# A change to a kernel

A Trainium2 kernel in raw Bass. Each change is traced through the code before it is run; then its result is given, and at the end why.

## The inputs

From the reference program:

~~~python
D_MODEL = 2048
BATCH = 1
SEQ = 256
DEPTH = 1
BLOCK = 128
N_BRANCH = 4
BRANCH_W = D_MODEL // 4
A_HEADS = 4
A_HD = BRANCH_W // (2 * A_HEADS)
B_WIDTH = BRANCH_W
B_BLOCKS = 8
B_CONV = 4
B_C = 8.0
C_HEADS = 4
C_HD = BRANCH_W // C_HEADS
D_HEADS = 8
D_KV = 2
D_GROUP = D_HEADS // D_KV
D_HD = BRANCH_W // D_HEADS
WINDOW = 128
D_FF = -(-8 * D_MODEL // (3 * 256)) * 256
IN_SIZES = (
    2 * A_HEADS * A_HD, 2 * A_HEADS * A_HD, 2 * A_HEADS * A_HD,
    B_WIDTH, B_WIDTH,
    C_HEADS * C_HD, C_HEADS * C_HD, C_HEADS * C_HD, C_HEADS,
    D_HEADS * D_HD, D_KV * D_HD, D_KV * D_HD,
    N_BRANCH * D_MODEL,
)
IN_COLS = sum(IN_SIZES)
RMS_EPS = 1e-6
NEG_INF = -1e30
HEAD_DIM = 128
N_MEM = 256
GRID_W = 64
DIL_PAIRS = ((128, 1), (512, 4), (2048, 16))
A_HEADS_PER_GROUP = 2
A_HEADS_2 = A_HEADS_PER_GROUP * len(DIL_PAIRS)
A_BLOCK = 64
B_Q_HEADS = 6
B_KV_HEADS = 2
B_QBLOCK = 128
ROPE_THETA = 10000.0
N_BRANCH_2 = 3
REL_BUCKETS = 32
REL_MAX_DIST = 1024
def setup_inputs(seed=0):
    out = dict(first_inputs(seed))
    for name, value in second_inputs(seed + 1).items():
        if name != "x":
            out[name + "_2"] = value
    return out
def setup_inputs(seed=0):
    import zlib
    import numpy as np
    out = dict(_drawn_inputs(seed))
    spreads = {}
    factors = {'b_gate': 8.0,
     'diff_lk1': 3.684,
     'diff_lq2': 3.863,
     'diff_subln': 5.655,
     'lru_ba': 8.0,
     'lru_bx': 8.0,
     'swa_sinks': 8.0,
     'norm_ffn': 3.802,
     'g_mix_2': 5.373,
     'g_qa_2': 8.0,
     'g_ka_2': 8.0,
     'g_qb_2': 8.0,
     'g_kb_2': 8.0,
     'g_mem_2': 8.0,
     'g_qc_2': 8.0,
     'g_kc_2': 8.0,
     'g_ffn_2': 8.0}
    for name, (base, spread) in spreads.items():
        noise = np.random.default_rng([zlib.crc32(name.encode()), seed]).standard_normal(out[name].shape)
        drawn = base * np.exp(spread * noise) if base else spread * noise
        out[name] = jnp.asarray(drawn.astype(out[name].dtype))
    for name, factor in factors.items():
        out[name] = (out[name] * factor).astype(out[name].dtype)
    return out
~~~

## The kernel

This version passes the check below. Parts that the changes do not touch are left out, as marked.

~~~python
import math
from contextlib import ExitStack
import numpy as np
import concourse.bass as bass
from concourse import mybir
F32 = mybir.dt.float32
F32R = mybir.dt.float32r
BF16 = mybir.dt.bfloat16
ALU = mybir.AluOpType
ACT = mybir.ActivationFunctionType
AX = mybir.AxisListType.X
P = 128
SEQ = 256
D = 2048
KT = D // P
BW = 512
NB = D // BW
D_FF = 5632
FF_PARTS = (6, 5)
# ... lines 20 to 24 left out
LAM_INIT = 0.8 - 0.6 * math.exp(0.0)
MASKED = -1e30
# ... lines 27 to 40 stand in the diff
                     Block(f"branch{n}{c}", f"w_branch{n}", c, 0, 4, BW, y)]
    plan += [full(f"out{j}", "w_out", j, "m") for j in range(NB)]
    def ffn(mark, gate, up, down, left):
        blocks, block = [], 0
# ... lines 45 to 61 left out
class Stream:
    def __init__(self):
        self.blocks = stream_plan()
        self.at = {b.label: i for i, b in enumerate(self.blocks)}
        self.chunks, self.halves, self.last_half = [], [], []
        handed = [0, 0]
        for i, b in enumerate(self.blocks):
            b.first, b.n = len(self.halves), b.kn // HALF_KT
            b.done = b.first + b.n
            b.slot = i % 2
            b.before = handed[b.slot]
            handed[b.slot] += b.frees
            b.after = handed[b.slot]
            for k in range(b.k0, b.k0 + b.kn, CHUNK_KT):
                n = min(CHUNK_KT, b.k0 + b.kn - k)
                self.halves += [(len(self.chunks), o, b.cols) for o in range(0, n, HALF_KT)]
                self.chunks.append((b.name, b.b, k, n, b.cols))
                self.last_half.append(len(self.halves) - 1)
    def __getitem__(self, label):
        return self.blocks[self.at[label]]
class Lanes:
    def __init__(self):
        self.movers, self.tasks, self.made, self.took = [], [], {}, []
# ... lines 85 to 104 left out
    def mover(self, name, part):
        self.movers.append([name, part, 0, 0])
# ... lines 107 to 120 left out
class Steps:
    def __init__(self, *names, head=()):
        self.names, self.head = names, head
# ... lines 124 to 150 left out
ROTATE = Steps("lo_a", "lo_b", "lo", "hi_a", "hi_b", "hi")
HEAD_RUNS = {"kc": [("kc", 0, 0, 4)], "qc": [("qc", 0, 0, 4)], "qb": [("qb", 0, 0, 4)],
# ... lines 153 to 158 stand in the diff
    return 2 if left == "y_dil" else 1
def turn_steps(j, left):
    return 2 if j == NB - 1 and left in ("m", "m2", "v", "v2") else 4
def walk(plan, lanes, stream, evacuate, part):
    def mover(name, *args):
        lanes.mover(name, part(name.split(":")[0], *args))
# ... lines 165 to 183 left out
    def residual(blocks, kind, left=None, gain=None):
# ... lines 185 to 191 left out
    def ffn(mark, left, gain):
        block = 0
        for half, n in enumerate(FF_PARTS):
# ... lines 195 to 203 left out
            last = half == len(FF_PARTS) - 1
# ... lines 205 to 211 left out
    for b in range(9):
        if b == 5:
            stream(plan["keep_misc"])
            evacuate("keep_misc", plan["keep_misc"])
            task("diff")
# ... lines 217 to 222 stand in the diff
            task("win")
    task("fox")
    mixing("", 4, ("lru", "diff", "win", "fox"))
# ... lines 226 to 255 left out
class Memory:
    def __init__(self, nc, ctx):
# ... lines 258 to 262 left out
        spot = self.spot
# ... lines 264 to 267 left out
        self.ident, self.diag_mask = self.small("ident", [P]), self.small("diag_mask", [P])
        self.ones, self.junk = self.small("ones", [SEQ]), self.small("junk", [BW], BF16)
# ... lines 270 to 279 left out
        self.left = {}
# ... lines 281 to 296 left out
        self.keep = (self.lxT, self.lgT, self.aqT, self.akT, self.av, self.dqT, self.cqT, self.ckT, self.cv)
        self.prob = [spot(f"prob{i}", r, 32 + 1.5 * i, [384]) for i in range(2)]
        self.probT = [spot(f"probT{i}", r, 35 + 1.5 * i, [384]) for i in range(2)]
# ... lines 300 to 306 stand in the diff
                                          spot("xc", q, 24, [4, SEQ]))
        self.gate = [spot(f"gate{i}", q, 4 * i, [2, BW]) for i in range(2)]
        self.mixed = spot("mixed", q, 8, [2, D])
        self.silu = [spot(f"silu{i}", q, 4 * i, [2, BW]) for i in range(2)]
# ... lines 311 to 321 left out
        self.stage_m = [spot(f"stage_m{i}", q, 44 + 2 * i, [BW]) for i in range(2)]
        self.stage = [spot(f"stage{i}", q, 2 * i, [BW]) for i in range(2)]
        self.turned, self.rope_work = spot("turned", q, 4, [BW]), spot("rope_work", q, 6, [4, 64])
        self.prob2 = [spot(f"prob2_{i}", r, 40 + 2 * i, [2, SEQ]) for i in range(2)]
        self.prob2T = [spot(f"prob2T_{i}", r, 44 + 2 * i, [2, SEQ]) for i in range(2)]
# ... lines 327 to 333 stand in the diff
        self.attn = [small[:, 4 * i:4 * i + 4] for i in range(4)]
        self.lam_col, self.diff_cols = col(1), col(4)
        self.neg_sink, self.sink_exp = col(8), col(4)
        self.squares = {"v": col(8), "u2": col(8), "v2": col(8), "mem": col(8)}
        self.row_scale = {"f1": (col(2), col(2), col(2)), "f2": (col(2), col(2), col(2))}
# ... lines 339 to 346 left out
        self.bank = [ctx.enter_context(nc.psum_tensor(f"misc{i}", [P, BW], F32)) for i in range(4)]
# ... lines 348 to 350 left out
    def spot(self, name, base, kb, shape, dtype=F32):
        return self.nc.alloc_sbuf_tensor_at(name, [P, *shape], dtype, offset=base + int(kb * KB))
# ... lines 353 to 361 left out
    def gain(self, which, k):
        return self.gain12[:, k:k + 1] if which == "12" else self.gains[:, which, k:k + 1]
SEMAPHORES = (
    "ident_landed", "gains_landed", "first_landed", *(f"xT_landed{j}" for j in range(NB)), "consts_landed", "filled", "act_warm",
# ... lines 366 to 372 stand in the diff
    "mem_landed", "mem_squares", "gain12_done", "q_gain_done",
# ... lines 374 to 379 left out
def tile(view, j):
    return view[:, j * P:(j + 1) * P]
def columns_of(view, j):
    return view[:, j * BW:(j + 1) * BW]
def sync_program(e, m, s, plan, dram, out):
    def load_chunk(c):
        name, b, k, n, cols = plan.chunks[c]
        if c >= RAW_SLOTS:
            e.wait_ge(s["w_lo_done"], plan.last_half[c - RAW_SLOTS] + 1)
        e.dma_start(m.raw[:, c % RAW_SLOTS, 0:n * cols], dram[name][b, :, k * cols:(k + n) * cols]).then_inc(
            s[f"raw_landed{c % RAW_SLOTS}"], 16)
    half = HALF_KT * BW
    e.dma_start(m.raw[:, 0, 0:half], dram["w_in"][0, :, 0:half]).then_inc(s["first_landed"], 16)
    e.dma_start(m.raw[:, 0, half:2 * half], dram["w_in"][0, :, half:2 * half]).then_inc(s["raw_landed0"], 16)
# ... lines 394 to 403 left out
    for j in range(NB):
# ... lines 405 to 407 left out
        e.wait_ge(s[f"acc_freed{b.slot}"], b.after)
        e.dma_start(columns_of(out[1], j), columns_of(m.resid[:, 1, :], j)).then_inc(s["tokens_stored"], 16)
    e.wait_ge(s["tokens_stored"], 16 * 2 * NB)
def pool_program(e, m, s, dram):
    scaled = [0]
    def inverse_root(o, squares, n, done):
        scaled[0] += 1
        e.tensor_scalar(o, squares, 1.0 / n, EPS, ALU.mult, ALU.add).then_inc(s["pool_scaled"], 1)
        e.wait_ge(s["pool_scaled"], scaled[0])
# ... lines 417 to 424 left out
    e.memset(m.ones[:, :], 1.0).then_inc(s["filled"], 1)
    e.memset(m.minus_half[:, :], -0.5).then_inc(s["filled"], 1)
    e.wait_ge(s["filled"], 2)
    e.memset(m.table[32:33, :], 1.0).then_inc(s["filled"], 1)
    e.wait_ge(s["filled"], 3)
    e.memset(m.cf_tok[:, :, :], 0.0).then_inc(s["filled"], 1)
    for name, to in (("c_diag_mask", m.diag_mask[:, :]), ("c_dist_a", m.dist_a[:, :]), ("c_dist_d", m.dist_d[:, :]),
# ... lines 432 to 435 left out
        e.dma_start(to, dram[name]).then_inc(s["consts_landed"], 16)
# ... lines 437 to 453 left out
    def final_row(j):
        e.dma_start(m.final_row[j % 2][:, :],
                    dram["norm_final"][0:1, j * BW:(j + 1) * BW].partition_broadcast(P)).then_inc(
# ... lines 457 to 482 left out
    for i in range(4):
# ... lines 484 to 486 left out
        for g in range(3):
            rows = dram["scratch_bias"][2 * g + hh]
# ... lines 489 to 491 left out
def tensor_program(e, m, s, plan):
    lanes = Lanes()
    ready, seen = {}, {}
    bank_free = [None] * 4
    turn = {"tile": 0, "task": 0, "hi": 0, "moved": 0}
    head_ready = {}
    def need(pair):
        sem, value = pair
        if seen.get(sem, 0) < value:
            seen[sem] = value
            e.wait_ge(s[sem], value)
    def freed(b):
        return (f"acc_freed{b.slot}", b.after)
    def task_bank():
        i = 2 + turn["task"] % 2
        turn["task"] += 1
        if bank_free[i]:
            need(bank_free[i])
        return i, m.bank[i]
    def tile_bank():
        i = turn["tile"] % 2
        turn["tile"] += 1
        if bank_free[i]:
            need(bank_free[i])
        return i, m.bank[i]
# ... lines 517 to 522 stand in the diff
    def stream(b):
        if b.before:
            need((f"acc_freed{b.slot}", b.before))
        v = m.acc[b.slot]
        left_hi, left_lo = m.left[b.left]
        for j in range(b.n):
# ... lines 529 to 531 left out
            for i in range(HALF_KT):
                kt = HALF_KT * j + i
                first, last = kt == 0, kt == b.kn - 1
                lanes.until(b.left, kt)
# ... lines 536 to 553 stand in the diff
        pass
    def moved(left, j):
        yield turn_steps(j, left)
        turn["moved"] += 1
        tiles = range(4 * j, 4 * j + 4)
        lanes.wrote(left, tiles)
        for k in tiles:
            ready[left, k] = ("moved_lo", turn["moved"])
        yield
    def x_move(j):
        for k in range(CHUNK_KT * j, CHUNK_KT * (j + 1)):
            ready["u", k] = ("u_lo", k + 1)
# ... lines 566 to 578 stand in the diff
            i, bank = task_bank()
            need(("consts_landed", 16 * 11))
# ... lines 581 to 591 left out
    def paired_scores(o, q, k, done):
        for qt, (a, b) in enumerate(SPANS):
            for n in range(2):
                rows = slice(64 * n, 64 * n + 64)
                mm = matmul(o[n][:, a:b], q[rows, qt * P:(qt + 1) * P], k[rows, 0:b - a], qt == 0)
        mm.then_inc(s[done], 1)
    def banded_scores(o, q, k, done, extra=None):
        for qt, (a, b) in enumerate(SPANS):
            mm = matmul(o[:, a:b], q[:, qt * P:(qt + 1) * P], k[:, 0:b - a], qt == 0, extra is None)
            if extra:
                mm = extra(o[:, a:b], qt)
        mm.then_inc(s[done], 1)
# ... lines 604 to 606 left out
        return matmul(o[:, P:SEQ], v[:, 1, vs], pT[:, 2 * P:3 * P], False, True)
    def diff():
# ... lines 609 to 616 stand in the diff
            yield 4
            i, bank = task_bank()
            need(("diff_dve", DIFF_DVE("p", h)))
            transposes(bank, [tile(m.prob[0], n) for n in range(3)], "diff_pe")
            bank_free[i] = ("diff_dve", DIFF_DVE("copy", h))
# ... lines 622 to 637 left out
    def win():
        i, bank = task_bank()
        need(freed(plan["keep_misc"]))
        transposes(bank, [m.dk_tok[:, 0, :], m.dk_tok[:, 1, :]], "win_pe")
        bank_free[i] = ("win_dve", WIN_DVE("dk"))
        yield
# ... lines 644 to 650 stand in the diff
            yield 4
            for kv in range(2):
# ... lines 653 to 659 left out
            for kv in range(2):
                rows = slice(64 * kv, 64 * kv + 64)
                mm = banded_av(bank[rows, :], m.dv, m.probT[kv], rows)
            mm.then_inc(s["win_pe"], 1)
            bank_free[i] = ready["y_win", j] = ("win_dve", WIN_DVE("y_lo", j))
            lanes.wrote("y_win", [j])
            yield
# ... lines 667 to 672 stand in the diff
        bank_free[i] = ("fox_dve", FOX_DVE("f"))
        yield 3 + 4 + 1 + 1 + 2
# ... lines 675 to 682 stand in the diff
                matmul(o, m.q_sums[0:36, h, qt * P:(qt + 1) * P], m.k_sums[0:36, h, 0:n], False, False)
                return matmul(o[:, n - P:n], m.ident[:, :], m.diag_mask[:, :], False, True)
            banded_scores(bank, m.cqT[:, h, :], m.ckT[:, h, :], "fox_pe", extra)
            bank_free[i] = ("fox_act", FOX_ACT("exp", h))
# ... lines 687 to 699 left out
    def gate_tanh(b, q):
# ... lines 701 to 751 left out
    def dense(name, n_heads, group, norms):
        while lanes.active(norms):
            yield
        kind, v = ("qc", m.vc) if name == "cross" else ("qb", m.vb)
        keys = {"qc": "kc", "qb": "kb"}[kind]
        values = plan["mem1" if name == "cross" else "in2_3"]
        for h in range(n_heads):
# ... lines 759 to 763 left out
            for qt in range(2):
                mm = matmul(bank[:, qt * SEQ:(qt + 1) * SEQ], m.dest[kind][:, h, qt * P:(qt + 1) * P],
                            m.dest[keys][:, kv, :], qt == 0)
            mm.then_inc(s[f"{name}_pe"], 1)
# ... lines 768 to 784 left out
    def dil():
# ... lines 786 to 788 left out
        for n in range(4):
# ... lines 790 to 810 left out
            for a in range(6):
                g, st = divmod(a, 2)
                mm = matmul(bank[:, 0:P], m.va[:, st, (2 * g + hh) * P:(2 * g + hh + 1) * P],
                            m.probdT[n % 2][:, g, st, :], a == 0, a == 5)
            mm.then_inc(s["dil_pe"], 1)
            yield
# ... lines 817 to 823 stand in the diff
    walk(plan, lanes, stream, evacuate, lambda name, *args: work[name](*args))
    return lanes.took
def scalar_program(e, m, s, plan, dram):
    lanes = Lanes()
    turn = {"turned": 0, "moved": 0, "split": 0, "junk": None, "head_squares": 0}
    def activate(o, a, func, **kw):
        return e.activation(o, a, func, **kw)
    def scaled(o, a, scale):
        return e.activation(o, a, ACT.Copy, scale=scale)
# ... lines 833 to 837 left out
    def split_ahead(h):
        while turn["split"] < min(h + min(AHEAD, h + 1) + 1, len(plan.halves)):
            n = turn["split"]
            c, o, cols = plan.halves[n]
# ... lines 842 to 845 left out
            if n >= PART_SLOTS:
                e.wait_ge(s["half_read"], n - PART_SLOTS + 1)
            e.activation(m.w_hi[:, n % PART_SLOTS, 0:HALF_KT * cols],
                         m.raw[:, c % RAW_SLOTS, o * cols:(o + HALF_KT) * cols], ACT.Copy).then_inc(s["w_hi_done"], 1)
            turn["split"] += 1
# ... lines 851 to 857 stand in the diff
            branch = plan[f"branch0{q - 2}"]
            e.wait_ge(s[f"acc_freed{branch.slot}"], branch.after)
# ... lines 860 to 863 left out
    def stream(b):
        if b.name == "w_gates":
            bias_in(b, b.b)
        for j in range(b.n):
            split_ahead(b.first + j)
            for i in range(HALF_KT):
                lanes.until(b.left, HALF_KT * j + i)
            lanes.step()
# ... lines 872 to 882 stand in the diff
            for t in range(2):
                scaled(m.dk_tok[:, t, :], v[:, t, 0:P], m.r_mix[:, t:t + 1])
                scaled(m.cf_tok[:, t, 0:4], v[:, t, P:P + 4], m.r_mix[:, t:t + 1])
                scaled(m.cf_tok[:, t, 32:36], v[:, t, P:P + 4], m.r_mix[:, t:t + 1])
                i = scaled(m.dv[:, t, :], v[:, t, P + 4:2 * P + 4], m.r_mix[:, t:t + 1])
            i.then_inc(freed, 1)
        elif kind == "scaled_gate":
            q = more[0]
            e.wait_ge(s["half_read"], b.done)
# ... lines 892 to 895 left out
            elif q >= 2:
                branch = plan[f"branch20{q - 2}"]
                e.wait_ge(s[f"acc_freed{branch.slot}"], branch.after)
            gate = m.gate[q % 2]
            activate(gate[:, 0, :], v[:, 0, :], ACT.Tanh, scale=m.half_r12[:, 0:1])
            activate(gate[:, 1, :], v[:, 1, :], ACT.Tanh, scale=m.half_r12[:, 1:2]).then_inc(freed, 1)
        elif kind == "ffn_gate":
            mark, i = more
            half_r = m.row_scale[mark][1]
            e.wait_ge(s["half_read"], b.done)
            if i == 0:
                e.wait_ge(s["ffn_scales"], 2 if mark == "f1" else 4)
            e.wait_ge(s["moved_lo"], turn["moved"])
            sig = m.silu[i % 2]
            activate(sig[:, 0, :], v[:, 0, :], ACT.Tanh, scale=half_r[:, 0:1])
            activate(sig[:, 1, :], v[:, 1, :], ACT.Tanh, scale=half_r[:, 1:2]).then_inc(s["ffn_tanh"], 1)
        elif kind == "heads":
            name = more[0]
            row_scale = m.r_mem if name == "mem0" else m.r12
            e.wait_ge(s["half_read"], b.done)
# ... lines 916 to 922 left out
            i.then_inc(freed, 1)
        elif kind == "values":
# ... lines 925 to 928 left out
            e.wait_ge(s["half_read"], b.done)
# ... lines 930 to 932 left out
            i.then_inc(freed, 1)
    def moved(left, j, turned, gain=None):
        yield turn_steps(j, left)
        turn["moved"] += 1
        hi = m.left[left][0]
        e.wait_ge(s["moved_turned"], turn["moved"])
        if gain is None:
            i = activate(hi[:, 4 * j:4 * j + 4, :], turned[:, :, :], ACT.Copy)
        else:
            for k in range(4 * j, 4 * j + 4):
                i = scaled(hi[:, k, :], turned[:, k - 4 * j, :], m.gain(gain, k))
        i.then_inc(s["moved_hi"], 1)
        lanes.wrote(left, range(4 * j, 4 * j + 4))
        yield
    def task_bank():
        turn["bank"] = turn.get("bank", -1) + 1
        return m.bank[2 + turn["bank"] % 2]
    def x_move(j):
# ... lines 951 to 953 left out
        for k in range(CHUNK_KT * j, CHUNK_KT * (j + 1)):
            scaled(m.left["u"][0][:, k, :], m.xT[:, k, :], m.gain(0, k)).then_inc(s["u_hi"], 1)
            lanes.wrote("u", [k])
        yield
    def rows():
        yield
        for j in range(NB):
            yield
            for t in range(2):
# ... lines 963 to 972 stand in the diff
        yield 1 + 4 + 1 + 4 + 1
# ... lines 974 to 985 left out
        activate(m.work[:, :, :], m.decay[:, :, :], ACT.Exp).then_inc(s["lru_act"], 1)
        yield
        activate(m.work2[:, :, :], m.decay[:, :, :], ACT.Tanh, scale=0.5).then_inc(s["lru_act"], 1)
# ... lines 989 to 993 left out
        activate(m.work[:, :, :], m.work[:, :, :], ACT.Sqrt).then_inc(s["lru_act"], 1)
        yield 3
        e.wait_ge(s["lru_dve"], LRU_DVE("cube3"))
        activate(m.work2[:, :, :], m.work2[:, :, :], ACT.Tanh, scale=math.sqrt(2 / math.pi)).then_inc(s["lru_act"], 1)
        yield 7
        e.wait_ge(s["lru_dve"], LRU_DVE("y"))
        activate(m.left["y_lru"][0][:, :, :], m.work[:, :, :], ACT.Copy).then_inc(s["lru_act"], 1)
# ... lines 1001 to 1010 left out
    def diff():
# ... lines 1012 to 1014 left out
        for h in range(4):
# ... lines 1016 to 1029 left out
            scaled(m.y_tok[h % 2][:, :, :], bank[:, 0:SEQ].rearrange("p (a b) -> p a b", a=2), 1.0).then_inc(
# ... lines 1031 to 1034 left out
            scaled(m.left["y_diff"][0][:, h, :], bank[:, 0:SEQ], m.diff_cols[:, 0:1]).then_inc(s["diff_act"], 1)
            lanes.wrote("y_diff", [h])
            yield
    def win():
# ... lines 1039 to 1063 left out
    def fox():
# ... lines 1065 to 1085 left out
    def gate_tanh(b, q):
# ... lines 1087 to 1106 left out
    def memory():
        for j in range(NB):
            yield 4
            e.wait_ge(s["mem_landed"], 48 * (j + 1))
            for k in range(CHUNK_KT * j, CHUNK_KT * (j + 1)):
                scaled(m.left["mem"][0][:, k, :], m.memT[:, k - CHUNK_KT * j, :], m.gain(5, k)).then_inc(s["mem_hi"], 1)
# ... lines 1113 to 1121 left out
    def table():
        yield 4
        for g in range(3):
# ... lines 1125 to 1128 left out
            scaled(m.bias_rows[0:2, :], bank[0:2, :], 1.0).then_inc(s["bias_rows_copied"], 1)
# ... lines 1130 to 1139 left out
    def heads(name, b):
# ... lines 1141 to 1146 left out
        def turn_heads(t):
            bank = m.bank[turn["turned"] % 2]
            turn["turned"] += 1
            e.wait_ge(s["tile_turned"], turn["turned"])
# ... lines 1151 to 1157 left out
        e.wait_ge(s[f"acc_freed{b.slot}"], b.after)
# ... lines 1159 to 1165 left out
    def dense(name, n_heads, group, norms):
        while lanes.active(norms):
            yield
        for h in range(n_heads):
# ... lines 1170 to 1186 left out
            scaled(pT[:, :, :], bank[:, :].rearrange("p (a b) -> p a b", a=2), 1.0).then_inc(s[f"{name}_act"], 1)
# ... lines 1188 to 1194 left out
    def dil():
# ... lines 1196 to 1198 left out
        for n in range(4):
            hh, qt = divmod(n, 2)
            flat = m.probd[n % 2][:, :, :].rearrange("p a b -> p (a b)")
            turned = m.probdT[n % 2][:, :, :, :].rearrange("p a b c -> p (a b c)")
# ... lines 1203 to 1210 left out
            for half in range(2):
                bank = task_bank()
                e.wait_ge(s["dil_pe"], DIL_PE(f"turn{half}", n))
                scaled(turned[:, 384 * half:384 * (half + 1)], bank[:, 0:384], 1.0).then_inc(s["dil_act"], 1)
# ... lines 1215 to 1222 left out
    e.dma_start(m.xT[:, 0:CHUNK_KT, :], dram["xT"][:, 0:CHUNK_KT, :]).then_inc(s["xT_landed0"], 16)
    e.dma_start(m.ident[:, :], dram["c_ident"]).then_inc(s["ident_landed"], 16)
# ... lines 1225 to 1231 stand in the diff
    walk(plan, lanes, stream, evacuate, lambda name, *args: work[name](*args))
    return lanes.took
def vector_program(e, m, s, plan):
# ... lines 1235 to 1238 left out
    def ts(o, a, s1, op0, s2=None, op1=None):
        return e.tensor_scalar(o, a, s1, None, op0) if op1 is None else e.tensor_scalar(o, a, s1, s2, op0, op1)
    def stt(o, a, c, b, op0, op1):
        return e.scalar_tensor_tensor(o, a, c, b, op0, op1)
    def split_ahead(h):
        while turn["split"] < min(h + min(AHEAD, h + 1) + 1, len(plan.halves)):
            n = turn["split"]
            c, o, cols = plan.halves[n]
            hi, lo = m.w_hi[:, n % PART_SLOTS, 0:HALF_KT * cols], m.w_lo[:, n % PART_SLOTS, 0:HALF_KT * cols]
            e.wait_ge(s["w_hi_done"], n + 1)
            tt(lo, m.raw[:, c % RAW_SLOTS, o * cols:(o + HALF_KT) * cols], hi.bitcast(F32), ALU.subtract).then_inc(
                s["w_lo_done"], 1)
            turn["split"] += 1
    def stream(b):
        for j in range(b.n):
            split_ahead(b.first + j)
            for i in range(HALF_KT):
                lanes.until(b.left, HALF_KT * j + i)
            lanes.step()
# ... lines 1258 to 1274 stand in the diff
            e.wait_ge(s["half_read"], b.done)
            stt(gate[:, 1, :], v[:, 1, :], m.r_mix[:, 1:2], gate[:, 0, :], ALU.mult, ALU.add)
            stt(gate[:, 0, :], v[:, 0, :], m.r_mix[:, 0:1], gate[:, 0, :], ALU.mult, ALU.add).then_inc(freed, 1)
        elif kind == "branch":
# ... lines 1279 to 1281 left out
            if mark:
                gate_block = plan[f"gate2{n}{c}"]
                e.wait_ge(s[f"acc_freed{gate_block.slot}"], gate_block.after)
            else:
                e.wait_ge(s["gate_tanh"], q + 1)
            e.wait_ge(s["half_read"], b.done)
# ... lines 1288 to 1290 left out
            i.then_inc(freed, 1)
            if n:
                e.wait_ge(freed, b.after)
# ... lines 1294 to 1296 left out
        elif kind in ("out", "down", "out_tokens"):
            j = more[0]
            e.wait_ge(s["half_read"], b.done)
# ... lines 1300 to 1307 left out
            i.then_inc(freed, 1)
        elif kind == "ffn_gate":
# ... lines 1310 to 1313 left out
            stt(sig[:, 1, :], sig[:, 1, :], 1.0, v[:, 1, :], ALU.add, ALU.mult).then_inc(freed, 1)
        elif kind == "ffn_up":
            gate_block, mark, i = more
            sig, half_r2 = m.silu[i % 2], m.row_scale[mark][2]
            e.wait_ge(s[f"acc_freed{gate_block.slot}"], gate_block.after)
            if i == 0:
                e.wait_ge(s["ffn_scales"], 2 if mark == "f1" else 4)
# ... lines 1321 to 1337 stand in the diff
        if gain is None:
            tiles = slice(4 * j, 4 * j + 4)
            i = tt(lo[:, tiles, :], turned[:, :, :], hi[:, tiles, :].bitcast(F32), ALU.subtract)
        else:
            for k in range(4 * j, 4 * j + 4):
                i = stt(lo[:, k, :], turned[:, k - 4 * j, :], m.gain(gain, k), hi[:, k, :].bitcast(F32), ALU.mult,
                        ALU.subtract)
        i.then_inc(s["moved_lo"], 1)
        lanes.wrote(left, range(4 * j, 4 * j + 4))
        yield
    def task_bank():
        turn["bank"] += 1
        return m.bank[2 + (turn["bank"] - 1) % 2]
# ... lines 1351 to 1355 left out
    def take_low(left, source, gain, k, hi_done, lo_done):
        hi, lo = m.left[left]
        e.wait_ge(s[hi_done], k + 1)
        stt(lo[:, k, :], source, m.gain(gain, k), hi[:, k, :].bitcast(F32), ALU.mult, ALU.subtract).then_inc(
            s[lo_done], 1)
        lanes.wrote(left, [k])
    def x_move(j):
# ... lines 1363 to 1365 left out
    def rows():
        yield 6
# ... lines 1368 to 1379 stand in the diff
            i.then_inc(s[done], 1)
            steps[0] += 1
            return steps[0]
        n = after(ts(v2, a, 2.0, ALU.add))
# ... lines 1384 to 1402 left out
    def lru():
        done, at = s["lru_dve"], LRU_DVE
        e.wait_ge(s["consts_landed"], 16 * 11)
        ts(m.half_bias[:, 0:4], m.lru_cols[:, 5, :], 0.5, ALU.mult).then_inc(done, 1)
        ts(m.half_bias[:, 4:8], m.lru_cols[:, 6, :], 0.5, ALU.mult).then_inc(done, 1)
        ts(m.neg, m.lru_cols[:, 7, :], -1.0, ALU.mult).then_inc(done, 1)
# ... lines 1409 to 1412 left out
        yield from log1p(m.soft, m.soft_e, m.soft_s, m.soft_s2, "lru_dve", at("e"))
        ts(m.neg, m.neg, 0.0, ALU.max).then_inc(done, 1)
        e.wait_ge(done, at("floor"))
        tt(m.soft, m.soft, m.neg, ALU.add).then_inc(done, 1)
# ... lines 1417 to 1423 stand in the diff
            for back in (1, 2, 3):
                e.wait_ge(done, at(f"conv{f}{back - 1}"))
                stt(m.xc[:, f, back:], m.lxT[:, f, 0:SEQ - back], m.lru_cols[:, 3 - back, f:f + 1],
# ... lines 1427 to 1438 left out
        stt(m.drive[:, :, :], m.drive[:, :, :], 1.0, m.xc[:, :, :], ALU.add, ALU.mult).then_inc(done, 1)
        yield 2
        e.wait_ge(s["lru_act"], LRU_ACT("tanh_half"))
        stt(m.work[:, :, :], m.work[:, :, :], 1.0, m.work2[:, :, :], ALU.add, ALU.mult).then_inc(done, 1)
        yield 2
        e.wait_ge(s["lru_act"], LRU_ACT("tanh"))
        ts(m.decay[:, :, :], m.work[:, :, :], 1.0, ALU.add).then_inc(done, 1)
        yield
        e.wait_ge(done, at("decay"))
        tt(m.work[:, :, :], m.decay[:, :, :], m.decay[:, :, :], ALU.mult).then_inc(done, 1)
        yield
        e.wait_ge(done, at("decay2"))
        stt(m.work[:, :, :], m.work[:, :, :], 1.0, m.work2[:, :, :], ALU.add, ALU.mult).then_inc(done, 1)
        yield
# ... lines 1453 to 1459 stand in the diff
        ts(m.work2[:, :, :], m.work2[:, :, :], 0.044715, ALU.mult, 1.0, ALU.add).then_inc(done, 1)
# ... lines 1461 to 1465 left out
        tt(m.drive[:, :, :], m.drive[:, :, :], m.work[:, :, :], ALU.mult).then_inc(done, 1)
        yield
        e.wait_ge(done, at("drive"))
        ts(m.drive[:, :, :], m.drive[:, :, :], 0.5, ALU.mult).then_inc(done, 1)
# ... lines 1470 to 1478 left out
        stt(m.lgT[:, :, :], m.work2[:, :, :], 1.0, m.lgT[:, :, :], ALU.add, ALU.mult).then_inc(done, 1)
        yield
        e.wait_ge(done, at("gelu"))
        stt(m.work[:, :, :], m.work[:, :, :], 0.5, m.lgT[:, :, :], ALU.mult, ALU.mult).then_inc(done, 1)
# ... lines 1483 to 1485 left out
        tt(lo[:, :, :], m.work[:, :, :], hi[:, :, :].bitcast(F32), ALU.subtract).then_inc(done, 1)
# ... lines 1487 to 1492 left out
    def diff():
        done, at = s["diff_dve"], DIFF_DVE
        lam, gain = m.attn[3], m.diff_cols
# ... lines 1496 to 1503 left out
        ts(m.lam_col, lam[:, 2:3], -LAM_INIT, ALU.add).then_inc(done, 1)
        ts(gain[:, 0:1], m.subln_col[:, :], 1.0 - LAM_INIT, ALU.mult).then_inc(done, 1)
        yield
        for h in range(4):
# ... lines 1508 to 1510 left out
            for n in range(2):
                stt(m.prob[n][:, :], m.dist_a[:, :], -slope, banks[n][:, 0:384], ALU.mult, ALU.add).then_inc(done, 1)
# ... lines 1513 to 1522 left out
            ts(r1, r1, m.lam_col, ALU.mult).then_inc(done, 1)
# ... lines 1524 to 1552 left out
    def win():
        done, at = s["win_dve"], WIN_DVE
        ts(m.neg_sink, m.sink_rows[:, :], -1.0, ALU.mult).then_inc(done, 1)
        bank = task_bank()
# ... lines 1557 to 1559 left out
        for j in range(4):
            banks = [task_bank(), task_bank()]
            e.wait_ge(s["win_pe"], WIN_PE("scores", j))
            for kv in range(2):
                slope = 2.0 ** (-8.0 * (4 * kv + j + 1) / 8)
                stt(m.prob[kv][:, :], m.dist_d[:, :], -slope, banks[kv][:, 0:384], ALU.mult, ALU.add).then_inc(done, 1)
# ... lines 1566 to 1568 left out
            for kv in range(2):
                negmax, n = m.attn[kv][:, 0:2], 4 * kv + j
                e.wait_ge(done, at(f"max{kv}", j))
                ts(negmax, negmax, m.neg_sink[:, n:n + 1], ALU.min).then_inc(done, 1)
# ... lines 1573 to 1593 left out
    def fox():
        done, at = s["fox_dve"], FOX_DVE
        rows = slice(0, 36)
        f, exp_f, v, v2 = (m.k_sums[rows, i, :] for i in range(4))
        log, neg = m.q_sums[rows, 0, :], m.q_sums[rows, 1, :]
        bank = task_bank()
# ... lines 1600 to 1646 left out
    def gate_tanh(b, q):
# ... lines 1648 to 1659 left out
    def ffn_rows(mark):
        r, half_r, half_r2 = m.row_scale[mark]
        left, first = ("v", 0) if mark == "f1" else ("v2", 2)
# ... lines 1663 to 1687 left out
    def norm():
# ... lines 1689 to 1706 left out
        ts(m.half_r12, m.r12, 0.5, ALU.mult).then_inc(s["normed"], 1)
    def heads(name, b):
        rotary = name in ("qb", "kb")
        n = 2 * HEADS.index(name)
        def scale(t):
# ... lines 1712 to 1720 left out
        def rotate(t):
# ... lines 1722 to 1726 left out
            x0, x1, work = pairs[:, :, :, 0], pairs[:, :, :, 1], m.rope_work[:, :, :]
# ... lines 1728 to 1730 left out
            tt(work, x1, sin, ALU.mult).then_inc(done, 1)
            e.wait_ge(done, at("lo_b", k))
            tt(outs[:, :, :, 0], outs[:, :, :, 0], work, ALU.subtract).then_inc(done, 1)
# ... lines 1734 to 1736 left out
            tt(work, x1, cos, ALU.mult).then_inc(done, 1)
            e.wait_ge(done, at("hi_b", k))
            tt(outs[:, :, :, 1], outs[:, :, :, 1], work, ALU.add).then_inc(done, 1)
# ... lines 1740 to 1760 left out
        done = s[f"{name}_dve"]
# ... lines 1762 to 1780 left out
    def dil():
# ... lines 1782 to 1784 left out
        done, at = s["dil_dve"], DIL_DVE
        for n in range(4):
# ... lines 1787 to 1801 left out
            ts(flat, flat, stat[:, 2:3], ALU.mult).then_inc(done, 1)
# ... lines 1803 to 1809 left out
            o = slice(qt * P, (qt + 1) * P)
            e.wait_ge(s["dil_act"], DIL_ACT("y_hi", n))
# ... lines 1812 to 1818 stand in the diff
    walk(plan, lanes, stream, evacuate, lambda name, *args: work[name](*args))
    return lanes.took
def build(nc, dram, out):
    plan = Stream()
    with ExitStack() as ctx:
# ... lines 1824 to 1836 left out
        block = ctx.enter_context(nc.Block())
# ... lines 1838 to 1849 left out
def constants():
    pos = np.arange(P, dtype=np.float32)
    diff = pos[:, None] - pos[None, :]
# ... lines 1853 to 1904 left out
    for to, of in (("xT", i["x"]), ("memT", i["mem_2"])):
# ... lines 1906 to 1939 left out
def kernel(**inputs):
# ... lines 1941 to 1944 left out
    dram = {n: nc.dram_tensor(f"in_{n}", v.shape, mybir.dt.from_np(v.dtype), kind="ExternalInput").ap()
            for n, v in arrays.items()}
    dram["scratch_bias"] = nc.dram_tensor("scratch_bias", (6, P, BW), F32, kind="Internal").ap()
    dram["scratch_rows"] = nc.dram_tensor("scratch_rows", (6, BW), F32, kind="Internal").ap()
# ... lines 1949 to 1952 left out
~~~

## The check

Each version is built for the chip and then run in the instruction-level simulator with its race detector on. The run must end, and the outputs must be finite and agree with the reference within bounds. A version can fail by a data race, a semaphore race, a deadlock, NaN or inf, wrong values, a read of memory that it has not written, or a refusal by the build. The simulator fills memory that was never written with NaN and refuses most reads of bytes that still belong to an earlier tile. The race detector takes semaphore waits and drains, with what follows from them, as order. Queue order serves between TensorE's matmuls and transposes, except in the row-tile case below; on another engine it does not order a compute instruction's write after an earlier compute instruction's read, whatever the distance. It also counts as data races, when nothing orders them, two engines on one PSUM bank and 32-partition quadrant, reads included; two matmuls from different row tiles of one tiling mode into one bank and quadrant; and two Pool instructions in which different Q7 cores both read or both write the same 16 partitions, the cores being counted from each operand's start partition. A wait on an engine's compute instruction covers its earlier compute instructions. Most reads of SBUF or PSUM bytes last written under another tensor's name are refused, padding included.

## Change 1, to the kernel above

~~~diff
--- before.py
+++ after.py
@@ -27,14 +27,14 @@
 KB = 1024
 SPANS = ((0, P), (P, 3 * P))
 class Block:
-    def __init__(self, label, name, b, k0, kn, cols, left, fm=0, frees=1):
+    def __init__(self, label, name, b, k0, kn, cols, left, frees=1):
         self.label, self.name, self.b, self.k0, self.kn, self.cols = label, name, b, k0, kn, cols
-        self.left, self.fm, self.frees = left, fm, frees
+        self.left, self.frees = left, frees
 def stream_plan():
     full = lambda label, name, b, left, **kw: Block(label, name, b, 0, KT, BW, left, **kw)
-    plan = [full(f"keep{b}", "w_in", b, "u", fm=0 if b == 4 else 4) for b in range(5)]
+    plan = [full(f"keep{b}", "w_in", b, "u") for b in range(5)]
     plan += [Block("keep_misc", "w_in_misc", 0, 0, KT, P + 4 + P, "u")]
-    plan += [full(f"keep{b}", "w_in", b, "u", fm=0 if b == 8 else 4) for b in range(5, 9)]
+    plan += [full(f"keep{b}", "w_in", b, "u") for b in range(5, 9)]
     for n, y in enumerate(("y_lru", "y_diff", "y_win", "y_fox")):
         for c in range(NB):
             plan += [full(f"gate{n}{c}", "w_gates", n * NB + c, "u"),
@@ -153,6 +153,7 @@
              "kb": [("qb", 4, 0, 2), ("kb", 0, 2, 4)], "a0": [("qa", 0, 0, 4)],
              "a1": [("qa", 4, 0, 2), ("ka", 0, 2, 4)], "a2": [("ka", 2, 0, 4)]}
 HEADS = tuple(HEAD_RUNS)
+KEEP_TURNED = (0, 1, 2, 3, 5, 6, 7)
 BLOCK_HEADS = {"mem0": "kc", "in2_0": "qc", "in2_1": "qb", "in2_2": "kb", "in2_5": "a0", "in2_6": "a1",
                "in2_7": "a2"}
 def parts_of(left):
@@ -217,6 +218,8 @@
         stream(plan[f"keep{b}"])
         lanes.finish("rows")
         evacuate("keep", plan[f"keep{b}"], b)
+        if b in KEEP_TURNED:
+            mover(f"keep_turn:{b}", plan[f"keep{b}"], b)
         if b == 1:
             task("lru")
         if b == 5:
@@ -300,7 +303,7 @@
         self.y_tok = [spot(f"y_tok{i}", r, 38 + i, [2, P]) for i in range(2)]
         self.lam_vec = spot("lam_vec", r, 36.75, [4, 64])
         self.q_sums, self.k_sums = spot("q_sums", r, 0, [4, SEQ]), spot("k_sums", r, 4, [4, SEQ])
-        self.diag_r, self.r_rows = spot("diag_r", q, 0, [2, P]), spot("r_rows", q, 1, [SEQ])
+        self.keep_tok = spot("keep_tok", q, 0, [2, BW])
         self.gate_w, self.decay, self.drive = (spot("lru_gate_w", q, 4, [8, P]), spot("decay", q, 8, [4, SEQ]),
                                                spot("drive", q, 12, [4, SEQ]))
         self.work, self.work2, self.xc = (spot("lru_work", q, 16, [4, SEQ]), spot("lru_work2", q, 20, [4, SEQ]),
@@ -327,7 +330,7 @@
         self.probd = [spot(f"probd{i}", r, 28 + 3 * i, [3, SEQ]) for i in range(2)]
         self.probdT = [spot(f"probdT{i}", r, 34 + 3 * i, [3, 2, P]) for i in range(2)]
         col = self.columns
-        self.squares_x, self.r_mix = col(8), col(2)
+        self.squares_x, self.r_mix, self.r_q64, self.r_q128 = col(8), col(2), col(2), col(2)
         self.half_bias, self.soft, self.soft_e, self.soft_s, self.soft_s2, self.neg = (
             col(8), col(4), col(4), col(4), col(4), col(4))
         small = col(16)
@@ -366,7 +369,7 @@
     *(f"x_landed{t}{j}" for t in range(2) for j in range(NB)), *(f"raw_landed{i}" for i in range(RAW_SLOTS)),
     "w_hi_done", "w_lo_done", "half_read", "acc_freed0", "acc_freed1",
     "u_hi", "u_lo", "mem_hi", "mem_lo", "tile_turned", "tile_hi", "moved_turned", "moved_hi", "moved_lo", "row_total", "row_root", "pool_scaled",
-    "x_squares", "diag_done", "rows_summed", "rows_copied", "cf_copied",
+    "x_squares", "q_scales", "keep_turned",
     "lru_dve", "lru_pe", "lru_act", "lam_landed", "diff_pe", "diff_dve", "diff_act", "diff_squares", "diff_root",
     "win_pe", "win_dve", "win_act", "fox_pe", "fox_dve", "fox_act",
     "bias_landed0", "bias_landed1", "gate_tanh", "mixed_added", "ffn_tanh", "ffn_scales", "v_squares", "u2_squares", "v2_squares",
@@ -517,6 +520,7 @@
     def matmul(o, w, x, start=True, stop=True):
         return e.matmul(o, w, x, start=start, stop=stop, skip_group_check=True)
     def transposes(o, tiles, done):
+        need(("ident_landed", 16))
         for i, a in enumerate(tiles):
             t = e.transpose(o[:, i * P:(i + 1) * P], a, m.ident[:, :])
         t.then_inc(s[done], 1)
@@ -536,18 +540,11 @@
                 need(ready[b.left, kt])
                 whi, wlo = hi[:, i * b.cols:(i + 1) * b.cols], lo[:, i * b.cols:(i + 1) * b.cols]
                 lhi, llo = left_hi[:, kt, :], left_lo[:, kt, :]
-                for f in range(b.fm):
-                    o = v[:, f // 2, (f % 2) * SEQ:(f % 2 + 1) * SEQ]
-                    mm = matmul(o, tile(whi, f), lhi, first and f % 2 == 0, last)
-                    mm = matmul(o, tile(whi, f), llo, False, last)
-                    mm = matmul(o, tile(wlo, f), lhi, False, last)
-                done = b.fm * P
-                for t in range(2 if done < b.cols else 0):
-                    o = v[:, t, 0:b.cols] if not done else v[:, 1, t * (b.cols - done):(t + 1) * (b.cols - done)]
-                    clears = first and (not done or t == 0)
-                    mm = matmul(o, tile(lhi, t), whi[:, done:b.cols], clears, last)
-                    mm = matmul(o, tile(lhi, t), wlo[:, done:b.cols], False, last)
-                    mm = matmul(o, tile(llo, t), whi[:, done:b.cols], False, last)
+                for t in range(2):
+                    o = v[:, t, 0:b.cols]
+                    mm = matmul(o, tile(lhi, t), whi, first, last)
+                    mm = matmul(o, tile(lhi, t), wlo, False, last)
+                    mm = matmul(o, tile(llo, t), whi, False, last)
             mm.then_inc(s["half_read"], 1)
             lanes.step()
     def evacuate(kind, b, *more):
@@ -566,13 +563,11 @@
             lanes.wrote("u", [k])
         yield
     def rows():
-        yield 8
-        i, bank = task_bank()
-        need(("diag_done", 1))
-        need(("filled", 1))
-        matmul(bank[:, 0:P], m.ones[:, 0:P], m.diag_r[:, 0, :], True)
-        matmul(bank[:, P:2 * P], m.ones[:, 0:P], m.diag_r[:, 1, :], False).then_inc(s["rows_summed"], 1)
-        bank_free[i] = ("rows_copied", 1)
+        yield 7
+    def keep_turn(block, b):
+        yield 4
+    def turned(b):
+        return ("keep_turned", KEEP_TURNED.index(b) + 1)
     def lru():
         yield 1 + 4 + 1 + 4 + 1
         for n in range(4):
@@ -609,8 +604,8 @@
         yield
         for h in range(4):
             banks = [task_bank(), task_bank()]
-            need(freed(plan["keep2"]))
-            need(freed(plan["keep3"]))
+            need(turned(2))
+            need(turned(3))
             paired_scores([bank for _, bank in banks], m.aqT[:, h, :], m.akT[:, h, :], "diff_pe")
             for n in range(2):
                 bank_free[banks[n][0]] = ("diff_dve", DIFF_DVE(f"logits{n}", h))
@@ -644,7 +639,7 @@
         for j in range(4):
             banks = [task_bank(), task_bank()]
             need(("win_dve", WIN_DVE("dk")))
-            need(freed(plan["keep5"]))
+            need(turned(5))
             paired_scores([bank for _, bank in banks], m.dqT[:, j, :], m.dkT, "win_pe")
             for kv in range(2):
                 bank_free[banks[kv][0]] = ("win_dve", WIN_DVE(f"logits{kv}", j))
@@ -667,6 +662,7 @@
     def fox():
         i, bank = task_bank()
         need(freed(plan["keep_misc"]))
+        need(("ident_landed", 16))
         for t in range(2):
             tr = e.transpose(bank[0:36, t * P:(t + 1) * P], m.cf_tok[:, t, :], m.ident[:, :])
         tr.then_inc(s["fox_pe"], 1)
@@ -675,8 +671,8 @@
         for h in range(4):
             i, bank = task_bank()
             need(("consts_landed", 16 * 11))
-            need(freed(plan["keep6"]))
-            need(freed(plan["keep7"]))
+            need(turned(6))
+            need(turned(7))
             need(("fox_dve", FOX_DVE("terms")))
             def extra(o, qt, h=h):
                 n = P * (qt + 1)
@@ -817,7 +813,7 @@
             bank_free[i] = ready["y_dil", hh] = ("dil_dve", DIL_DVE("y_lo", n))
             lanes.wrote("y_dil", [hh])
             yield
-    work = {"x_move": x_move, "rows": rows, "lru": lru, "diff": diff, "win": win, "fox": fox, "gate_tanh": gate_tanh,
+    work = {"x_move": x_move, "rows": rows, "keep_turn": keep_turn, "lru": lru, "diff": diff, "win": win, "fox": fox, "gate_tanh": gate_tanh,
             "mixed_move": mixed_move, "row_squares": row_squares, "resid_move": resid_move, "ffn_rows": ffn_rows,
             "hidden_move": hidden_move, "memory": memory, "final_rows": final_rows, "table": table, "norm": norm,
             "heads": heads, "dense": dense, "dil": dil}
@@ -851,7 +847,7 @@
     def bias_in(b, q):
         assert not lanes.active("lru")
         if q == 0:
-            e.wait_ge(s[f"acc_freed{plan['keep7'].slot}"], plan["keep7"].after)
+            e.wait_ge(s["keep_turned"], len(KEEP_TURNED))
         elif q == 1:
             e.wait_ge(s["lru_dve"], LRU_DVE("y_lo"))
         elif q < 2 + NB:
@@ -872,11 +868,19 @@
     def evacuate(kind, b, *more):
         v = m.acc[b.slot]
         freed = s[f"acc_freed{b.slot}"]
-        if kind == "keep" and not b.fm:
+        if kind == "keep":
+            n = more[0]
+            to, scale = m.keep[n], {2: m.r_q64, 5: m.r_q64, 6: m.r_q128}.get(n, m.r_mix)
             e.wait_ge(s["half_read"], b.done)
             e.wait_ge(s["row_root"], 1)
-            scaled(m.keep[more[0]][:, 0, :], v[:, 0, :], m.r_mix[:, 0:1])
-            scaled(m.keep[more[0]][:, 1, :], v[:, 1, :], m.r_mix[:, 1:2]).then_inc(freed, 1)
+            if n in KEEP_TURNED:
+                to = m.keep_tok
+                if n:
+                    e.wait_ge(s["keep_turned"], KEEP_TURNED.index(n))
+            if n == 2:
+                e.wait_ge(s["q_scales"], 1)
+            scaled(to[:, 0, :], v[:, 0, :], scale[:, 0:1])
+            scaled(to[:, 1, :], v[:, 1, :], scale[:, 1:2]).then_inc(freed, 1)
         elif kind == "keep_misc":
             e.wait_ge(s["half_read"], b.done)
             e.wait_ge(s["filled"], 4)
@@ -963,10 +967,9 @@
                 e.wait_ge(s[f"x_landed{t}{j}"], 16)
                 square_sum(columns_of(m.resid[:, t, :], j), m.squares_x[:, NB * t + j:NB * t + j + 1],
                            "x_squares", 2 * j + t + 1)
-        yield 3
-        bank = task_bank()
-        e.wait_ge(s["rows_summed"], 1)
-        scaled(m.r_rows[:, :], bank[:, 0:SEQ], 1.0).then_inc(s["rows_copied"], 1)
+        yield 2
+    def keep_turn(block, b):
+        yield 4
     def lru():
         e.wait_ge(s["lru_dve"], LRU_DVE("e"))
         activate(m.soft_e, m.soft_e, ACT.Exp).then_inc(s["lru_act"], 1)
@@ -1225,7 +1228,7 @@
     e.wait_ge(s["filled"], 2)
     scaled(m.junk[:, 0:16], m.minus_half[:, :], 1.0).then_inc(s["act_warm"], 1)
     turn["junk"] = ("act_warm", 1)
-    work = {"x_move": x_move, "rows": rows, "lru": lru, "diff": diff, "win": win, "fox": fox, "gate_tanh": gate_tanh,
+    work = {"x_move": x_move, "rows": rows, "keep_turn": keep_turn, "lru": lru, "diff": diff, "win": win, "fox": fox, "gate_tanh": gate_tanh,
             "mixed_move": mixed_move, "row_squares": row_squares, "resid_move": resid_move, "ffn_rows": ffn_rows,
             "hidden_move": hidden_move, "memory": memory, "final_rows": final_rows, "table": table, "norm": norm,
             "heads": heads, "dense": dense, "dil": dil}
@@ -1258,17 +1261,7 @@
     def evacuate(kind, b, *more):
         v = m.acc[b.slot]
         freed = s[f"acc_freed{b.slot}"]
-        if kind == "keep" and b.fm:
-            to = m.keep[more[0]]
-            scale = {2: 64 ** -0.5, 5: 64 ** -0.5, 6: 128 ** -0.5}.get(more[0], 1.0)
-            rows = m.r_rows[:, :].unsqueeze(1).to_broadcast([P, 2, SEQ])
-            if more[0] == 0:
-                e.wait_ge(s["rows_copied"], 1)
-            e.wait_ge(s["half_read"], b.done)
-            stt(to[:, 0:2, :], v[:, 0, :].rearrange("p (a b) -> p a b", a=2), scale, rows, ALU.mult, ALU.mult)
-            stt(to[:, 2:4, :], v[:, 1, :].rearrange("p (a b) -> p a b", a=2), scale, rows, ALU.mult,
-                ALU.mult).then_inc(freed, 1)
-        elif kind == "biased_gate":
+        if kind == "biased_gate":
             q = more[0]
             gate = m.gate[q % 2]
             e.wait_ge(s[f"bias_landed{q % 2}"], 16 * (q // 2 + 1))
@@ -1321,17 +1314,18 @@
             e.wait_ge(s["half_read"], b.done)
             stt(sig[:, 0, :], sig[:, 0, :], half_r2[:, 0:1], v[:, 0, :], ALU.mult, ALU.mult)
             stt(sig[:, 1, :], sig[:, 1, :], half_r2[:, 1:2], v[:, 1, :], ALU.mult, ALU.mult).then_inc(freed, 1)
-    def moved(left, j, tokens, turned, gain=None):
+    def turn_squares(tokens, turned, steps, done):
         squares = tokens.rearrange("p t (m n b) -> p t m n b", m=4, n=4)
         to = turned[:, :, :].rearrange("p m (t i b) -> p t m i b", t=2, i=4)
-        per_step = 16 // turn_steps(j, left)
         for n in range(16):
             i, f = divmod(n, 4)
             mm = e.transpose(to[32 * f:32 * f + 32, :, :, i, :], squares[32 * i:32 * i + 32, :, :, f, :])
             if n == 15:
-                mm.then_inc(s["moved_turned"], 1)
-            if (n + 1) % per_step == 0:
+                mm.then_inc(s[done], 1)
+            if (n + 1) % (16 // steps) == 0:
                 yield
+    def moved(left, j, tokens, turned, gain=None):
+        yield from turn_squares(tokens, turned, turn_steps(j, left), "moved_turned")
         turn["moved"] += 1
         hi, lo = m.left[left]
         e.wait_ge(s["moved_hi"], turn["moved"])
@@ -1368,12 +1362,11 @@
         row_total(m.squares_x, "x_squares", 8)
         yield
         e.wait_ge(s["row_root"], 1)
-        e.wait_ge(s["ident_landed"], 16)
-        for t in range(2):
-            i = ts(m.diag_r[:, t, :], m.ident[:, :], m.r_mix[:, t:t + 1], ALU.mult)
-        i.then_inc(s["diag_done"], 1)
-        yield
-        task_bank()
+        ts(m.r_q64, m.r_mix, 64 ** -0.5, ALU.mult)
+        ts(m.r_q128, m.r_mix, 128 ** -0.5, ALU.mult).then_inc(s["q_scales"], 1)
+    def keep_turn(block, b):
+        e.wait_ge(s[f"acc_freed{block.slot}"], block.after)
+        yield from turn_squares(m.keep_tok[:, :, :], m.keep[b], 4, "keep_turned")
     def log1p(o, a, v, v2, done, n):
         steps = [n]
         def after(i):
@@ -1417,7 +1410,7 @@
         e.wait_ge(done, at("soft"))
         ts(m.soft, m.soft, -4.0, ALU.mult).then_inc(done, 1)
         yield
-        e.wait_ge(s[f"acc_freed{plan['keep0'].slot}"], plan["keep0"].after)
+        e.wait_ge(s["keep_turned"], KEEP_TURNED.index(0) + 1)
         for f in range(4):
             ts(m.xc[:, f, :], m.lxT[:, f, :], m.lru_cols[:, 3, f:f + 1], ALU.mult, m.lru_cols[:, 4, f:f + 1],
                ALU.add).then_inc(done, 1)
@@ -1453,7 +1446,7 @@
         e.wait_ge(done, at("loss"))
         ts(m.work[:, :, :], m.work[:, :, :], -1.0, ALU.mult, 2.0 ** -100, ALU.max).then_inc(done, 1)
         yield
-        e.wait_ge(s[f"acc_freed{plan['keep1'].slot}"], plan["keep1"].after)
+        e.wait_ge(s["keep_turned"], KEEP_TURNED.index(1) + 1)
         tt(m.work2[:, :, :], m.lgT[:, :, :], m.lgT[:, :, :], ALU.mult).then_inc(done, 1)
         yield
         e.wait_ge(done, at("cube1"))
@@ -1812,7 +1805,7 @@
             tt(lo[:, hh, o], bank[:, 0:P], hi[:, hh, o].bitcast(F32), ALU.subtract).then_inc(done, 1)
             lanes.wrote("y_dil", [hh])
             yield
-    work = {"x_move": x_move, "rows": rows, "lru": lru, "diff": diff, "win": win, "fox": fox, "gate_tanh": gate_tanh,
+    work = {"x_move": x_move, "rows": rows, "keep_turn": keep_turn, "lru": lru, "diff": diff, "win": win, "fox": fox, "gate_tanh": gate_tanh,
             "mixed_move": mixed_move, "row_squares": row_squares, "resid_move": resid_move, "ffn_rows": ffn_rows,
             "hidden_move": hidden_move, "memory": memory, "final_rows": final_rows, "table": table, "norm": norm,
             "heads": heads, "dense": dense, "dil": dil}
~~~

### Trace

1. Hunks in order.
   - `Block` loses `fm`; the `keep` blocks become plain full blocks.
   - `KEEP_TURNED = (0, 1, 2, 3, 5, 6, 7)`; `walk` adds a mover `keep_turn:{b}` after each such evacuation.
   - `diag_r` and `r_rows` (q + 0 and q + 1 KiB) give way to `keep_tok` `[2, BW]` at q + 0.
   - Columns `r_q64`, `r_q128` are new. Semaphores `diag_done`, `rows_summed`, `rows_copied`, `cf_copied` go; `q_scales`, `keep_turned` come.
   - TensorE: `ident_landed` waits, one matmul form, `rows` only yields, users wait `turned(b)`.
   - ScalarE: evacuates every keep block; `bias_in` waits `keep_turned` at 7.
   - VectorE: `turn_squares` split out of `moved`, `keep_turn` added, `rows` writes the q scales, and the lru waits move to `keep_turned`.

2. Matmul form. Each `kt` now issues three matmuls per `t` into `v[:, t, 0:512]`, which is 2048 bytes, one bank per `t`. `start` is `first` only for the first matmul of each `t`. With `kt == 0`, t = 0 clears its bank and t = 1 clears the other, so neither clears a partial sum of its neighbour. `keep_misc`, with 260 columns, follows the same path.

3. Does the output still mean the same? Formerly tile f gave features on partitions and tokens along the row. Now `keep_tok[p, t, feature]` holds token 128t + p. `turn_squares` reads `squares[32i:32i+32, :, :, f, :]`, shape [32, 2, 4, 32], for tokens 128t + 32i + a and features 128m + 32f + b. It writes `to[32f:32f+32, :, :, i, :]`, partitions 32f + b, row m, token 128t + 32i + a. That is the old layout. The Trainium skill's page "VectorE: DVE Perf Modes" says that this transpose works on independent 32x32 blocks, and the sixteen calls place the blocks themselves.

4. Scaling. The token is now the partition during evacuation, so `r_mix[:, t:t+1]` is the right per-partition scale. Keep 2 and 5 take `r_q64`, keep 6 takes `r_q128`, matching the old factors. VectorE writes both after `row_root` 1; the second carries `q_scales`, and a wait on it covers the first. ScalarE waits `q_scales` 1 at n = 2, which also holds for 5 and 6. The two instructions come in the last resume of `rows`, and `lanes.finish("rows")` puts them before keep0's evacuation.

5. Step counts of `rows`. TensorE yields 7; ScalarE yields 1 + 4 + 2 = 7; VectorE yields 6 + 1 = 7. Before, all gave 8. Each engine lost exactly one `task_bank()` call, so banks 2 and 3 alternate alike on all three. `keep_turn` yields 4 on TensorE and ScalarE, and on VectorE at n = 3, 7, 11, 15.

6. Reuse of `keep_tok`. `acc_freed` values are keep0 slot 0 at 1, keep1 slot 1 at 1, keep2 slot 0 at 2, keep3 slot 1 at 2, keep4 slot 0 at 3, misc slot 1 at 3, keep5 slot 0 at 4, keep6 slot 1 at 4, keep7 slot 0 at 5. VectorE waits for `block.after` before reading. The increment sits on the second activation and covers the first.
   - n = 0 has no earlier reader.
   - n = 1 waits `keep_turned` 1, n = 2 waits 2, n = 3 waits 3.
   - n = 5 waits index 4, which is keep3's turn; keep4 goes straight to `m.keep[4]`.
   - n = 7 waits 6.
   So each overwrite follows the last read of the old contents.

7. Can ScalarE at keep1 wait for a turn that VectorE cannot reach? VectorE issues keep0's turns within `lanes.step()` calls of keep1's stream, needing about four resumes. CHUNK_KT = 4 follows from `NB` moves covering 16 tiles; HALF_KT is unprinted, but two halves per chunk would give 8 steps. The turns wait only for keep0's evacuation, which ScalarE issued before keep1's stream. The next turns repeat this. Keep7's turns fall in keep8's stream, before ScalarE's `bias_in` of the first gate waits for 7. The body of `Lanes` is left out.

8. VectorE waiting on itself: lru waits `keep_turned` 1 before `xc`. The task is added after keep1's evacuation, and keep0's turn had to be issued during keep1. The wait for 2 comes after the decay chain, far beyond four steps. Both increments precede their waits in program order.

9. TensorE users. `turned(2)` = 3, `turned(3)` = 4, `turned(5)` = 5, `turned(6)` = 6, `turned(7)` = 7. Could `win` ask for 5 while VectorE's win waits for its scores ahead of keep5's last turn? `diff` is queued earlier and takes many steps for its four heads; if tasks run in turn, win begins long after. The deciding queue code is omitted, so this remains a small risk.

10. Removed waits. `diag_done` had carried `ident_landed` to TensorE. Now `transposes` asks for 16 itself, and fox asks before its own `e.transpose`; its later `m.ident` matmul follows. `filled` 1 had covered `m.ones`; TensorE's `consts_landed` 176 comes from Pool DMAs issued after Pool waited `filled` 3, so the memset is ordered for work after that. VectorE's lost `half_read` wait leaves `w_lo` reuse: VectorE waits `w_hi_done` n + 1, whose ScalarE instruction followed `half_read` for the slot, so the order carries through.

11. Space and aliases. `keep_tok` takes 2 x 512 x 4 = 4096 bytes, ending where `lru_gate_w` begins at q + 4. `gate[0]` occupies the same 4 KiB; its bias load now waits for `keep_turned` 7, the last reader. If `xT` shared those bytes, `half_read` for keep0 would already follow `u_lo`. Four more floats of columns are asked for; the column allocator's limit is not printed.

12. Semaphore ownership. Keep evacuations increment `acc_freed` only on ScalarE; the next VectorE increment on a slot waits `half_read`, which follows TensorE's wait on `b.before`. No two increments compete. `assert not lanes.active("lru")` depends on unprinted stepping: if a mover took a task's step, 24 steps would go from lru's share. Nothing printed shows that.

13. Weighing. No printed line gives a fault. The riskiest access is ScalarE's overwrite of `keep_tok` while VectorE transposes the previous block; `e.wait_ge(s["keep_turned"], KEEP_TURNED.index(n))` closes it. What remains are the hidden lane scheduling and column capacity. The forecast is a pass.

Verdict before the run: it passes the check (chance of passing: 83 in 100).

### Result

The version passed the check. It also gave the right result on a Trainium2 chip.

## Why change 1 passed

A near version failed with a data race:

~~~text
RaceCondition: Single-core race (core 0)
READ(ident_53) without proper synchronization with prior op WRITE(ident_53) that updates ident_landed to 16, but this READ only waited on ident_landed >= 0. The prior op is SDMA packets on HWDGE queue of Activation (qActDynamicHW) engines 0,1,2,3,4,5,6,7,8,9,10,11,12,13,14,15 (#2 on engine 0).
Prior Instruction I-1426 : ACT DMACopy out=[dt.float32@ident_53_set:[[128, 128], [1, 128]]] in=[dt.float32@in_c_ident_set:[[128, 128], [1, 128]]] queue=qActDynamicHW mode=Copy oob_is_err=True cce_op=AluOpType.bypass single_packet=False ant_dge_precooked=True  update:S[ident_landed]+=16
[cut]
~~~

From that version to this one:

~~~diff
--- before.py
+++ after.py
@@ -521,4 +521,5 @@
         return e.matmul(o, w, x, start=start, stop=stop, skip_group_check=True)
     def transposes(o, tiles, done):
+        need(("ident_landed", 16))
         for i, a in enumerate(tiles):
             t = e.transpose(o[:, i * P:(i + 1) * P], a, m.ident[:, :])
@@ -662,4 +663,5 @@
         i, bank = task_bank()
         need(freed(plan["keep_misc"]))
+        need(("ident_landed", 16))
         for t in range(2):
             tr = e.transpose(bank[0:36, t * P:(t + 1) * P], m.cf_tok[:, t, :], m.ident[:, :])
~~~

The easiest place to break was the read of `m.ident` on TensorE. Before the change, VectorE ran `e.wait_ge(s["ident_landed"], 16)` and then raised `diag_done`, on which TensorE waited before its `rows` matmuls. That chain also ordered every later TensorE read of the identity. The change removes it together with `diag_r`.

The identity is loaded by a DMA on the Activation queue, `e.dma_start(m.ident[:, :], dram["c_ident"])`. In this version `need(("ident_landed", 16))` stands at the head of `transposes` and again in `fox` before its direct `e.transpose` calls, which do not go through the helper. `fox`'s later matmul with `m.ident` follows that second wait.

The near version lacks just these two lines. Its message reports a read of `ident_53` that "only waited on ident_landed >= 0" against the load that takes the semaphore to 16. The reader's instruction is cut, so it is likely a TensorE transpose. The deciding rule comes from the stated check and the message: between a DMA and a compute instruction, order comes from semaphore waits and drains, with what follows from them. The Trainium skill's page "DMA: Bandwidth & Descriptors" agrees that only the full 16 means all data landed.

The reuse of `keep_tok` is held separately by `e.wait_ge(s["keep_turned"], KEEP_TURNED.index(n))`.

The trace in hindsight. The forecast was right. Step 10 decided it: it listed the waits that left with `diag_done` and found that `transposes` and `fox` now ask for 16 themselves. Step 13 named the `keep_tok` overwrite as the riskiest access; the near run shows that the identity load was a real hazard too, while removing the `keep_tok` wait was not run. Steps 7, 9, 11 and 12 rested on left-out lines: `HALF_KT` and the body of `Lanes`, the task queue, the column limit, and the assertion on `lru`. The pass settles those doubts for the build and the simulator; the separate chip run gave the right result.

To carry over. When a change removes a block whose semaphore chain carried a DMA's landing to another engine, list that engine's remaining reads of the loaded bytes, and check that each now follows a wait for that landing, including reads that bypass a shared helper.
